# A change to a kernel

A Trainium2 kernel in Tile. Each change is traced through the code before it is run; then its result is given, and at the end why.

## The inputs

From the reference program:

~~~python
D_MODEL = 1024
BATCH = 1
SEQ = 1024
DEPTH = 1
FOX_HEADS = 8
FOX_HEAD_DIM = 64
FOX_WIDTH = FOX_HEADS * FOX_HEAD_DIM
RET_HEADS = 4
RET_HEAD_DIM = 128
RET_WIDTH = RET_HEADS * RET_HEAD_DIM
MIX_WIDTH = FOX_WIDTH + RET_WIDTH
D_FF = 4 * D_MODEL
Q_BLOCK = 128
RET_CHUNK = 128
ROPE_BASE = 10000.0
EPS = 1e-6
N_MOD = 6
IN_COLS = 4 * FOX_WIDTH + FOX_HEADS + 4 * RET_WIDTH
kernel_name = "hybrid_fox_retention_adaln_block"
_drawn_inputs = setup_inputs
def setup_inputs(seed: int = 0) -> dict:
    key = jax.random.key(seed)
    ks = jax.random.split(key, 16)
    nrm = jax.random.normal
    f32 = jnp.float32
    return {
        "x": nrm(ks[0], (BATCH, SEQ, D_MODEL), f32),
        "c": nrm(ks[1], (BATCH, D_MODEL), f32),
        "w_ada": nrm(ks[2], (DEPTH, D_MODEL, N_MOD * D_MODEL), f32) * (0.5 * D_MODEL ** -0.5),
        "b_ada": nrm(ks[3], (DEPTH, N_MOD * D_MODEL), f32) * 0.02,
        "w_in": nrm(ks[4], (DEPTH, D_MODEL, IN_COLS), f32) * D_MODEL ** -0.5,
        "b_forget": 2.0 + 0.5 * nrm(ks[5], (DEPTH, FOX_HEADS), f32),
        "q_norm_gain": 1.0 + 0.05 * nrm(ks[6], (DEPTH, FOX_HEAD_DIM), f32),
        "k_norm_gain": 1.0 + 0.05 * nrm(ks[7], (DEPTH, FOX_HEAD_DIM), f32),
        "fox_out_gain": 1.0 + 0.05 * nrm(ks[8], (DEPTH, FOX_HEADS, FOX_HEAD_DIM), f32),
        "ret_out_gain": 1.0 + 0.05 * nrm(ks[9], (DEPTH, RET_HEADS, RET_HEAD_DIM), f32),
        "w_out": nrm(ks[10], (DEPTH, MIX_WIDTH, D_MODEL), f32) * MIX_WIDTH ** -0.5,
        "w_mlp_in": nrm(ks[11], (DEPTH, D_MODEL, D_FF), f32) * D_MODEL ** -0.5,
        "w_mlp_out": nrm(ks[12], (DEPTH, D_FF, D_MODEL), f32) * D_FF ** -0.5,
    }
def setup_inputs(seed=0):
    import zlib
    import numpy as np
    out = dict(_drawn_inputs(seed))
    spreads = {}
    factors = {'b_forget': 2.821,
     'q_norm_gain': 8.0,
     'k_norm_gain': 8.0,
     'fox_out_gain': 8.0,
     'ret_out_gain': 8.0}
    for name, (base, spread) in spreads.items():
        noise = np.random.default_rng([zlib.crc32(name.encode()), seed]).standard_normal(out[name].shape)
        drawn = base * np.exp(spread * noise) if base else spread * noise
        out[name] = __import__('jax').numpy.asarray(drawn.astype(out[name].dtype))
    for name, factor in factors.items():
        out[name] = (out[name] * factor).astype(out[name].dtype)
    return out
~~~

## The kernel

This version passes the check below. Parts that the changes do not touch are left out, as marked.

~~~python
import math
from contextlib import ExitStack
import numpy as np
import concourse.bass as bass
import concourse.tile as tile
from concourse import mybir
from concourse.masks import make_identity
from concourse._compat import with_exitstack
F32 = mybir.dt.float32
F32R = mybir.dt.float32r
AF = mybir.ActivationFunctionType
ALU = mybir.AluOpType
AX = mybir.AxisListType
PSUM = bass.MemoryType.PSUM
DRAM = bass.MemoryType.DRAM
P = 128
S = 1024
D = 1024
NT = S // P
NK = D // P
FH, FD = 8, 64
RH, RD = 4, 128
FW = FH * FD
RW = RH * RD
DFF = 4 * D
EPS = 1e-6
OFF_FL = 4 * FW
OFF_R = OFF_FL + FH
CH = 512
NEG = -3.0e38
GAMMA = [1.0 - 2.0 ** (-5.0 - h) for h in range(RH)]
def _log1p_coefs(deg=10):
    k = np.arange(200)
    node = 0.5 + 0.5 * np.cos(np.pi * (k + 0.5) / 200)
    p = np.polynomial.chebyshev.Chebyshev.fit(node, np.log1p(node) / node, deg, domain=[0, 1])
    return [float(v) for v in p.convert(kind=np.polynomial.Polynomial).coef]
# ... lines 37 to 56 left out
):
    nc = tc.nc
    V, A, G, T, Q = nc.vector, nc.scalar, nc.gpsimd, nc.tensor, nc.sync
    cp = ctx.enter_context(tc.tile_pool(name="cp", bufs=1))
    wp = ctx.enter_context(tc.tile_pool(name="wp", bufs=1))
    dp = ctx.enter_context(tc.tile_pool(name="dp", bufs=1, space=DRAM))
    def tagged(tag, bufs):
        def make(shape, name, dt=F32):
            return wp.tile(shape, dt, tag=tag, name=name, bufs=bufs)
        return make
    s8 = tagged("s8", 18)
    mr = tagged("mr", 2)
# ... lines 69 to 73 left out
    def f32(ap):
        return ap.bitcast(F32)
    ident = cp.tile([P, P], F32, name="ident")
    make_identity(nc, ident)
    tri = cp.tile([P, P], F32, name="tri")
    G.memset(tri, 1.0)
    G.affine_select(out=tri, in_=tri, compare_op=ALU.is_ge, fill=0.0, base=0, pattern=[[1, P]], channel_multiplier=-1)
    sm = cp.tile([P, 210], F32, name="sm")
    used = [0]
    def cols(n):
        used[0] += n
        return sm[:, used[0] - n : used[0]]
# ... lines 86 to 94 left out
    def mod(m, k):
        return mcol[:, 8 * m + k : 8 * m + k + 1]
    rows_d = dp.tile([2, D], F32, name="rows_d")
    z_d = dp.tile([FH, S], F32, name="z_d")
    lf_d = dp.tile([FH, S], F32, name="lf_d")
    nc_d = dp.tile([FH, S], F32, name="nc_d")
    gf_d = dp.tile([S, FW], F32, name="gf_d")
    mixr_d = dp.tile([NT // 2, P, 4 * CH], F32, name="mixr_d")
    x2_d = [dp.tile([P, 2 * D], F32, name=f"x2_d{n}") for n in range(4)]
    u_d = [[dp.tile([P, 4 * CH], F32, name=f"u_d{q}{n}") for n in range(4)] for q in range(4)]
    wd_d = [[dp.tile([P, 4 * CH], F32, name=f"wd_d{q}{n}") for n in range(4)] for q in range(4)]
    def rsqrt_(ap, n):
        G.tensor_tensor(ap, ap, mhalf.to_broadcast([P, n]), op=ALU.pow)
    def split_w(raw_ap, h_ap, l_ap, eng=V):
        A.copy(h_ap, raw_ap)
        return eng.tensor_tensor(l_ap, raw_ap, f32(h_ap), op=ALU.subtract)
    px = ctx.enter_context(tc.tile_pool(name="px", bufs=1, space=PSUM))
    pT = ctx.enter_context(tc.tile_pool(name="pT", bufs=2, space=PSUM))
    pA = ctx.enter_context(tc.tile_pool(name="pA", bufs=1, space=PSUM))
    p1 = ExitStack()
    pb = p1.enter_context(tc.tile_pool(name="pb", bufs=4, space=PSUM))
    def xbank(name):
        return px.tile([P, CH], F32, tag="x", name=name)
    def bank(name):
        return pb.tile([P, CH], F32, tag="b", name=name)
    def tbank(name):
        return pT.tile([P, CH], F32, tag="T", name=name)
    def abank(name):
        return pA.tile([P, CH], F32, tag="A", name=name)
    turn = [tbank, tbank, abank]
    def rbank(name):
        turn.append(turn.pop(0))
        return turn[-1](name)
    wada_v = w_ada.rearrange("(p j) e -> p j e", j=8)
# ... lines 129 to 132 left out
    def load_ada_m(k):
        ada_m[k] = s8([P, 8, 2, P], f"wam{k}")
        for m in range(2):
            Q.dma_start(ada_m[k][:, :, m, :], wada_v[:, :, m * D + k * P : m * D + (k + 1) * P])
# ... lines 137 to 139 left out
    def load_x(g):
        xg[g] = s8([P, 2, D], f"x{g}")
        for i in range(2):
            Q.dma_start(xg[g][:, i, :], x_v[g][:, i, :])
    def load_first_w():
        wr = raw([P, 2, CH], "wr_first")
        Q.dma_start(wr, win_v[:, 0:2, OFF_R + 3 * RW : OFF_R + 4 * RW])
        early.append(wr)
    load_ada_m(0)
    load_x(0)
# ... lines 150 to 155 left out
    V.tensor_tensor(c_act, c_act, c_sb, op=ALU.mult)
# ... lines 157 to 161 left out
    def ada_sum(w):
        for j in range(2):
            V.tensor_scalar(w[:, j], w[:, j], c_act[:, j : j + 1], None, op0=ALU.mult)
        for j in range(2, 8):
            a = w[:, j % 2]
            V.scalar_tensor_tensor(a, w[:, j], c_act[:, j : j + 1], a, op0=ALU.mult, op1=ALU.add)
    def ada_cols(w, ms, k, n):
        ps = xbank(f"mps{ms[0]}_{k}")
        for i, m in enumerate(ms):
            for j in range(n):
                T.matmul(ps[:, i : i + 1], w[:, j, i, :], ones, start=(j == 0), stop=(j == n - 1))
        for i, m in enumerate(ms):
            V.tensor_tensor(mod(m, k), ps[:, i : i + 1], bT[:, 8 * m + k : 8 * m + k + 1], op=ALU.add)
    def ada_stages(m, k, n):
        w = (mr if n > 1 else ra)([P, 8, n * P], f"wa{m}_{k}")
        def load():
            at = m * D + k * P
            tc.keep_in_program_order(A.dma_start(w, wada_v[:, :, at : at + n * P]))
        def sums():
            tc.keep_in_program_order(V.tensor_scalar(w[:, 0], w[:, 0], c_act[:, 0:1], None, op0=ALU.mult))
            for j in range(1, 8):
                V.scalar_tensor_tensor(w[:, 0], w[:, j], c_act[:, j : j + 1], w[:, 0], op0=ALU.mult, op1=ALU.add)
        def cols_():
            ps = xbank(f"mps{m}_{k}")
            for i in range(n):
                T.matmul(ps[:, i : i + 1], w[:, 0, i * P : (i + 1) * P], ones, start=True, stop=True)
            at = slice(8 * m + k, 8 * m + k + n)
            V.tensor_tensor(mcol[:, at], ps[:, 0:n], bT[:, at], op=ALU.add)
        return load, sums, cols_
    def norm_x(t):
        xt = xg[t // 2][:, t % 2, :]
        rr = r_x[:, t : t + 1]
        A.activation(ra([P, D], f"xsq{t}"), xt, AF.Square, accum_out=rr)
        V.tensor_scalar(rr, rr, 1.0 / D, EPS, op0=ALU.mult, op1=ALU.add)
        rsqrt_(rr, 1)
        V.tensor_scalar(xt, xt, rr, None, op0=ALU.mult)
    hT = {}
    def make_hT(k, half):
# ... lines 200 to 208 left out
        for dst in (h32, ht[:, 0, hs]):
            A.activation(dst, tp, AF.Identity, bias=mod(0, k), scale=mod(1, k))
        V.tensor_tensor(ht[:, 1, hs], h32, f32(ht[:, 0, hs]), op=ALU.subtract)
    def load_win(k, col, name):
        wr = raw([P, 2, CH], f"wr_{name}_{k}")
        Q.dma_start(wr, win_v[:, k : k + 2, col : col + CH])
        return wr
    def proj_group(name, col, half, evac, hook=None, banks=None):
        toks = range(4 * half, 4 * half + 4)
        ps, wr = {}, None
        for k in range(NK):
# ... lines 220 to 225 left out
            for n, t in enumerate(toks):
# ... lines 227 to 229 left out
                hl = hT[k][:, 1, t * P : (t + 1) * P]
                T.matmul(ps[t], hh, ws[:, 0, :], start=(k == 0), stop=False)
                T.matmul(ps[t], hh, ws[:, 1, :], start=False, stop=False)
                T.matmul(ps[t], hl, ws[:, 0, :], start=False, stop=(k == NK - 1))
        for t in toks:
            evac(t, ps[t])
    def proj_block(name, col, evac, hook=None):
        for half in range(2):
            proj_group(name, col, half, evac, hook)
    def copy_out(t, dst, src):
        if t % 2 == 0:
            A.copy(dst, src)
        else:
            V.tensor_copy(dst, src)
    nat = {}
    def nat_tile(name, t):
        if (name, t // 4) not in nat:
            nat[name, t // 4] = s8([P, 4, CH], f"{name}{t // 4}")
        return nat[name, t // 4][:, t % 4, :]
    fox = {}
    def fox_tile(name, n):
        if (name, n) not in fox:
            fox[name, n] = s8([P, 2, NT, P], f"{name}{n}")
        return fox[name, n]
    def fox_pair_of(name, pr):
        return fox[name, pr // 2][:, pr % 2]
# ... lines 256 to 275 left out
    def evac_rope(name):
        def go(t, ps):
# ... lines 278 to 292 left out
            G.tensor_tensor(as_, dv, cs[:, t, 64:128].unsqueeze(1).to_broadcast([P, 2 * RH, 64]), op=ALU.mult)
            V.tensor_tensor(dv[:, 0::2, :], ac[:, 0::2, :], as_[:, 1::2, :], op=ALU.subtract)
            V.tensor_tensor(dv[:, 1::2, :], as_[:, 0::2, :], ac[:, 1::2, :], op=ALU.add)
        return go
    def pinned(dst, src):
        tc.keep_in_program_order(Q.dma_start(dst, src))
    def load_gain(g):
        t = f4([P, CH], f"gain_{g.tensor.name}")
        Q.dma_start(t, g.partition_broadcast(P))
        return t
    def evac_rg(t, ps):
        d = nat_tile("gr", t)
        A.activation(d, ps, AF.Sigmoid)
        V.tensor_tensor(d, ps, d, op=ALU.mult)
        G.tensor_tensor(d, d, tabs["ret"], op=ALU.mult)
    def evac_og(t, ps):
        sg = t2([P, CH], f"sgf{t}")
        A.activation(sg, ps, AF.Sigmoid)
        G.tensor_tensor(sg, sg, tabs["fox"], op=ALU.mult)
        Q.dma_start(gf_d[t * P : (t + 1) * P, :], sg)
    def forget_logits():
# ... lines 314 to 318 left out
        V.tensor_copy(wf, wfr)
        V.tensor_tensor(wf[:, :, 32:40], wfr[:, :, 0:8], f32(wf[:, :, 0:8]), op=ALU.subtract)
        zz = s8([P, 2, S], "zz")
        z, zl = zz[:, 0, :], zz[:, 1, :]
        for half in range(2):
            fp = bank(f"fp{half}")
            hs = slice(half * CH, (half + 1) * CH)
            for k in range(NK):
                T.matmul(fp[:40, :], wf[:, k, :], hT[k][:, 0, hs], start=(k == 0), stop=False)
                T.matmul(fp[:40, :], wf[:, k, :], hT[k][:, 1, hs], start=False, stop=(k == NK - 1))
            A.copy(zl[:FH, hs], fp[32:40, :])
            V.scalar_tensor_tensor(z[:FH, hs], fp[:FH, :], bfc[:FH, :], zl[:FH, hs], op0=ALU.add, op1=ALU.add)
        Q.dma_start(z_d, z[:FH, :])
    def log_gates():
        W = S // 16
# ... lines 334 to 337 left out
        V.tensor_scalar(zz, zz, 0.0, None, op0=ALU.min)
# ... lines 339 to 344 left out
        G.tensor_tensor(p_, p_, e, op=ALU.mult)
        G.tensor_tensor(p_, zz, p_, op=ALU.subtract)
        Q.dma_start(lf_d.rearrange("h (a w) -> (h a) w", w=W), p_)
    def forget_cumsum():
        cc = s8([P, 2, S], "cc")
        Q.dma_start(cc[:FH, 0, :], lf_d)
        V.tensor_tensor_scan(
            cc[:FH, 1, :], ones[:FH, :].to_broadcast([FH, S]), cc[:FH, 0, :], 0.0, op0=ALU.mult, op1=ALU.subtract
        )
        Q.dma_start(nc_d, cc[:FH, 1, :])
    mix_ret = {}
    def retention():
        st = None
        for ch in range(NT):
# ... lines 359 to 383 left out
            for r in range(RH):
                T.matmul(op[:, hd[r]], kT[:, hd[r]], v[:, hd[r]], start=True, stop=(ch == 0))
                if ch:
                    T.matmul(op[:, hd[r]], qT[:, hd[r]], st[:, hd[r]], start=False, stop=True)
            yield
            if ch + 1 < NT:
# ... lines 390 to 420 left out
            A.copy(mx[:, 0, :], mp)
            V.tensor_tensor(mx[:, 1, :], mp, f32(mx[:, 0, :]), op=ALU.subtract)
            if ch % 2:
                Q.dma_start(mixr_d[ch // 2], f32(mix_ret[ch // 2].rearrange("p c m e -> p (c m e)")))
# ... lines 425 to 428 left out
    def plan(at, n, d_sum, d_col):
        m, k = cols_left[0]
        del cols_left[:n]
        stages = []
        def begin():
            stages.extend(ada_stages(m, k, n))
            stages[0]()
        todo[at].append(begin)
        todo[at + d_sum].append(lambda: stages[1]())
        todo[at + d_col].insert(0, lambda: stages[2]())
    for n in range(10):
# ... lines 440 to 444 left out
    def ada_hook(k):
        for step in todo.pop(0) if todo else ():
            step()
    def ret_hook(n):
        def go(k):
            ada_hook(k)
            for _ in range(n):
                next(ret, None)
        return go
    def ahead(stage):
        def go(k):
            if k == 0:
                stage(0)
            if k + 1 < NK:
                stage(k + 1)
        return go
    def first_stage(k):
        if k + 4 < NK:
            load_ada_m(k + 4)
        if k in (4, 5):
            load_x(k - 2)
        if k == 6:
            tabs["ret"] = load_gain(ret_gain)
        ada_sum(ada_m[k])
        V.tensor_tensor(ada_m[k][:, 0], ada_m[k][:, 0], ada_m[k][:, 1], op=ALU.add)
        ada_cols(ada_m[k], [0, 1], k, 1)
        make_hT(k, 0)
# ... lines 472 to 491 left out
    def evac_rv(t, ps):
        copy_out(t, nat_tile("rv", t), ps)
# ... lines 494 to 501 left out
    ROWS = ((lo, hi), (hi, lo))
# ... lines 503 to 508 left out
    def prep_pair(pr):
        klt, kt, qt, wh = (s8([P, 2, S], f"{name}{pr}", dt) for name, dt in (("kl", F32R), ("kt", F32R), ("qt", F32R), ("wh", F32)))
        split = {}
        def part(name, half):
            if half:
                if name == "fk":
                    split[name] = ra([P, S], f"{name}H{pr}", F32R), klt[:, 0, :]
                else:
                    split[name] = wh[:, 1, :].bitcast(F32R), wh[:, 0, :].bitcast(F32R)
            hd, rest = split[name]
            tp = xbank(f"{name}p{pr}{half}")
            for i in range(4):
                T.transpose(tp[:, i * P : (i + 1) * P], fox_pair_of(name, pr)[:, half * 4 + i, :], ident)
            hs = slice(half * CH, (half + 1) * CH)
            if name == "fk":
                A.copy(hd[:, hs], tp)
                V.tensor_tensor(rest[:, hs], tp, f32(hd[:, hs]), op=ALU.subtract)
            else:
                A.activation(hd[:, hs], tp, AF.Identity, scale=qkg)
                V.scalar_tensor_tensor(rest[:, hs], tp, qkg, f32(hd[:, hs]), op0=ALU.mult, op1=ALU.subtract)
            if half:
                return
# ... lines 531 to 536 left out
            for n, (own, oth) in enumerate(ROWS):
                Q.dma_start(f32(qt[own, n, :]), f32(hd[own, :]))
                Q.dma_start(f32(qt[oth, n, :]), f32(rest[own, :]))
            for n in range(2):
                Q.dma_start(wh[:, n, :], nc_d[2 * pr + n, :].partition_broadcast(P))
        return (klt, kt, qt, wh), [lambda name=name, half=half: part(name, half) for name in ("fk", "fq") for half in (1, 0)]
    def first_pair(pr):
        klt, kt, qt, wh = (s8([P, 2, S], f"{name}{pr}", dt) for name, dt in (("kl", F32R), ("kt", F32R), ("qt", F32R), ("wh", F32)))
        rests = []
        for n in range(2):
            Q.dma_start(wh[:, n, :], nc_d[2 * pr + n, :].partition_broadcast(P))
        def part(name, half):
            tp = rbank(f"{name}p{pr}{half}")
            for i in range(4):
                T.transpose(tp[:, i * P : (i + 1) * P], fox_pair_of(name, pr)[:, half * 4 + i, :], ident)
            hs = slice(half * CH, (half + 1) * CH)
            if name == "fk":
                for n, (own, _) in enumerate(ROWS):
                    A.copy(kt[own, n, hs], tp[own, :])
                for n, (own, _) in enumerate(ROWS):
                    V.tensor_tensor(klt[own, n, hs], tp[own, :], f32(kt[own, n, hs]), op=ALU.subtract)
            else:
                if half:
                    rests.append(ra([P, S], f"fqL{pr}", F32R))
                for n, (own, _) in enumerate(ROWS):
                    A.activation(qt[own, n, hs], tp[own, :], AF.Identity, scale=qkg[own, :])
                for n, (own, _) in enumerate(ROWS):
                    V.scalar_tensor_tensor(
                        rests[0][own, hs], tp[own, :], qkg[own, :], f32(qt[own, n, hs]), op0=ALU.mult, op1=ALU.subtract
                    )
            if half:
                return
            for n, (own, oth) in enumerate(ROWS):
# ... lines 570 to 572 left out
                else:
                    Q.dma_start(f32(qt[oth, n, :]), f32(rests[0][own, :]))
        return (klt, kt, qt, wh), [lambda name=name, half=half: part(name, half) for name in ("fk", "fq") for half in (1, 0)]
    for _ in ret:
        pass
    parts = []
    def prep_hook(k):
        nonlocal ops
        ada_hook(k)
        if k == 0:
            ops, made = first_pair(0)
            parts.extend(made)
        elif k % 2 == 0:
            parts.pop(0)()
# ... lines 587 to 590 left out
    for n, m in enumerate((2, 5)):
# ... lines 592 to 595 left out
        Q.dma_start(rows_d[n, :].rearrange("(k p) -> k p", p=P), gs)
    for part in parts:
        part()
    p1.close()
    p2 = ExitStack()
    pS = p2.enter_context(tc.tile_pool(name="pS", bufs=2, space=PSUM))
    pV = p2.enter_context(tc.tile_pool(name="pV", bufs=2, space=PSUM))
    turn2 = [tbank, lambda name: pV.tile([P, CH], F32, tag="V", name=name)]
    def score_units(pr, i, ops, den, ps):
        klt, kt, qt, wh = ops
        W = (i + 1) * P
        dg = slice(i * P, W)
        mcs = [(nm2[n][:, i : i + 1], ma2[n][:, i % 4 : i % 4 + 1]) for n in range(2)]
        def unit(c0):
# ... lines 610 to 615 left out
            sp = [pS.tile([P, CH], F32, tag="S", name=f"S{pr}{n}{i}{c0}")[:, : c_.stop - c0] for n in range(2)]
            for n in range(2):
                T.matmul(sp[n], qt[:, n, dg], kt[:, n, c_], start=True, stop=False)
                T.matmul(sp[n], qt[:, n, dg], klt[:, n, c_], start=False, stop=True)
            for n in range(2):
                V.tensor_tensor_reduce(
# ... lines 622 to 629 left out
            def exps():
                for n in range(2):
                    A.activation(
                        ps[n][:, :W], ps[n][:, :W], AF.Exp, bias=mcs[n][0], scale=-1.0,
                        accum_out=den[:, 2 * i + n : 2 * i + n + 1],
                    )
# ... lines 636 to 640 left out
        def turned():
            for j in js:
                i0 = max(j - 2 * gg, 0)
                tp = turn2[j2 // 2 % 2](f"pt{pr}{gg}{j}").rearrange("p (n q) -> p n q", n=2)
                for n in range(2):
                    for i in range(i0, 2):
                        T.transpose(tp[:, n, i * P : (i + 1) * P], ps[i][n][:, j * P : (j + 1) * P], ident)
                pts[j] = r2([P, 2, 2 * P], f"pT{pr}{gg}{j}")
                (V.tensor_copy if j % 2 else A.copy)(pts[j][:, :, i0 * P :], tp[:, :, i0 * P :])
        def times():
            for j in js:
                i0 = max(j - 2 * gg, 0)
                at = slice(gg % 2 * 2 * P + i0 * P, (gg % 2 + 1) * 2 * P)
                for n, (own, _) in enumerate(ROWS):
                    T.matmul(
                        av[own, at],
                        fox_pair_of("fv", pr)[:, j, n * FD : (n + 1) * FD],
                        pts[j][:, n, i0 * P :],
                        start=(j == 0),
                        stop=(j == 2 * gg + 1),
                    )
        return turned, times
    def load_gate(pr):
        gt2[pr] = (raw if pr < 3 else ra)([P, NT, P], f"gt{pr}")
        Q.dma_start(gt2[pr], gf_d[:, pr * P : (pr + 1) * P].rearrange("(t p) d -> p t d", p=P))
    def finish_half(pr, g, av, den):
        gt = gt2[pr][:, 4 * g : 4 * g + 4, :]
        at = t2([P, CH], f"avT{pr}{g}")
# ... lines 669 to 673 left out
        V.scalar_tensor_tensor(dn, dn, EPS, dn, op0=ALU.mult, op1=ALU.mult)
        box = []
        def rows():
            nb = xbank(f"nb{pr}{g}")
            for i in range(4):
                T.transpose(nb[:, i * P : (i + 1) * P], at[:, i * P : (i + 1) * P], ident)
            box.append(nb)
            A.activation(o, nb, AF.Square)
            V.tensor_reduce(rr, ov, axis=AX.X, op=ALU.add)
            V.scalar_tensor_tensor(rr, rr, 1.0 / FD, dn, op0=ALU.mult, op1=ALU.add)
            rsqrt_(rr, 8)
        def norm():
            V.tensor_tensor(
                ov, box[0].rearrange("p (a d) -> p a d", d=FD), rr.unsqueeze(2).to_broadcast([P, 8, FD]), op=ALU.mult
            )
            G.tensor_tensor(o, o, gt.rearrange("p t d -> p (t d)"), op=ALU.mult)
        def turned():
            if mix_fox[pr] is None:
                mix_fox[pr] = s8([P, 2, S], f"mixf{pr}", F32R)
            mx = mix_fox[pr]
            tp = xbank(f"mtp{pr}{g}")
            for i in range(4):
                T.transpose(tp[:, i * P : (i + 1) * P], o[:, i * P : (i + 1) * P], ident)
            hs = slice(g * CH, (g + 1) * CH)
            A.copy(mx[:, 0, hs], tp)
            V.tensor_tensor(mx[:, 1, hs], tp, f32(mx[:, 0, hs]), op=ALU.subtract)
        return [rows, norm, None, turned]
    def reload_ret(g, make):
        mix_ret[g] = make([P, 2, 2, CH], f"mixr_{g}", F32R)
        Q.dma_start(f32(mix_ret[g].rearrange("p c m e -> p (c m e)")), mixr_d[g])
# ... lines 704 to 718 left out
    def first_scores(k):
        if k in (1, 2, 4, 5):
            exps = first.pop(0)()
            if exps:
                exps()
    proj_group("fv", 2 * FW, 1, evac_fox("fv"), first_scores, banks=[xbank, tbank, tbank, abank])
    LAG = 3
# ... lines 726 to 730 left out
    scores, values, waiting = [], [], None
    rnd = 0
    def open_step(pr, gg):
# ... lines 734 to 741 left out
        if (pr, gg) == (3, 2):
            reload_ret(0, s8)
            reload_ret(1, s8)
            for n in range(4):
                x2.append(s8([P, 2, D], f"x2_{n}"))
                Q.dma_start(x2[n], x_v[n])
        ps = p_of[pr, gg] = numerators(pr, gg)
        return [u for i in (1, 0) for u in score_units(pr, 2 * gg + i, ops, den2[pr % 2], ps[i])]
    def open_values(pr, gg):
        if gg % 2:
            av_of[pr, gg // 2] = abank(f"av{pr}{gg // 2}")
        return [(pr, gg, value_unit(pr, gg, p_of[pr, gg], av_of[pr, gg // 2], 2 * u), u == gg) for u in range(gg + 1)]
    nxt = exps = None
    ENG = mybir.EngineType
    load_gate(0)
    with tc.manual_schedule(engines={ENG.PE, ENG.Activation, ENG.DVE, ENG.Pool}):
        while ahead_s or scores or ahead_v or values or waiting or exps:
            if not values and ahead_v and ready.get(ahead_v[0], 1 << 30) <= rnd:
                values = open_values(*ahead_v.pop(0))
            if not scores and ahead_s:
                pr, gg = ahead_s[0]
                if pr == 0 or (pr - 1, gg) in done:
                    at_s = ahead_s.pop(0)
                    scores = open_step(*at_s)
            new = values.pop(0) if values else None
            if new:
                new[2][0]()
            if exps:
                exps = exps()
            if scores:
                exps = scores.pop(0)()
                if not scores:
                    ready[at_s] = rnd + LAG
            if later:
                piece = later.pop(0)
                if piece:
                    piece()
            if waiting:
                pr, gg, unit, end = waiting
                unit[1]()
                if end:
                    done.add((pr, gg))
                    if gg % 2 == 0:
                        later += finish_half(pr, gg // 2, av_of[pr, gg // 2], den2[pr % 2])
            waiting = new
            rnd += 1
    last = [p for p in later if p]
    reload_ret(2, mr)
    reload_ret(3, mr)
    p2.close()
    p3 = ExitStack()
    pb3 = p3.enter_context(tc.tile_pool(name="pb3", bufs=4, space=PSUM))
    turn3 = [lambda name: pb3.tile([P, CH], F32, tag="b3", name=name)] * 4 + [abank, xbank]
    def bank3(name):
        turn3.append(turn3.pop(0))
        return turn3[-1](name)
    gm = f4([P, D], "gm")
    Q.dma_start(gm, rows_d[0, :].partition_broadcast(P))
    wout_v = w_out.rearrange("(k p) e -> p k e", p=P)
    def x2_tok(t):
        return x2[t // 2][:, t % 2, :]
    def out_group(name, rows, nk, hf, toks, lhs, gate, hook=None):
        ps = {}
        wr = None
        cs_ = slice(hf * CH, (hf + 1) * CH)
        for kk in range(nk):
            if hook:
                hook(kk)
            if kk % 2 == 0:
                wr = raw([P, 2, CH], f"wr_{name}_{kk}")
                Q.dma_start(wr, rows(kk, cs_))
            w = wr[:, kk % 2, :]
            ws = f4([P, 2, CH], f"ws_{name}_{kk}", F32R)
            split_w(w, ws[:, 0, :], ws[:, 1, :])
            for n, t in enumerate(toks):
                if kk == 0:
                    ps[t] = bank3(f"po_{name}_{t}")
                lh, ll = lhs(kk, t)
                T.matmul(ps[t], lh, ws[:, 0, :], start=(kk == 0), stop=False)
                T.matmul(ps[t], lh, ws[:, 1, :], start=False, stop=False)
                T.matmul(ps[t], ll, ws[:, 0, :], start=False, stop=(kk == nk - 1))
        for t in toks:
            xs = x2_tok(t)[:, cs_]
            tmp = t2([P, CH], f"ga{name}{t}")
            V.tensor_tensor(tmp, ps[t], gate[:, cs_], op=ALU.mult)
            G.tensor_tensor(xs, tmp, xs, op=ALU.add)
    def mix_lhs(kk, t):
        if kk < 4:
            m = mix_ret[t // 2][:, t % 2]
            return m[:, 0, kk * P : (kk + 1) * P], m[:, 1, kk * P : (kk + 1) * P]
        m = mix_fox[kk - 4]
        return m[:, 0, t * P : (t + 1) * P], m[:, 1, t * P : (t + 1) * P]
    def wout_rows(kk, cs_):
        k = (kk + 4) % 8
        return wout_v[:, k : k + 2, cs_]
    h2r, h2 = {}, {}
    def h2_norm(t):
        xt = x2_tok(t)
        rr = r_x[:, t : t + 1]
        A.activation(ra([P, D], f"x2sq{t}"), xt, AF.Square, accum_out=rr)
        V.tensor_scalar(rr, rr, 1.0 / D, EPS, op0=ALU.mult, op1=ALU.add)
        rsqrt_(rr, 1)
        xn = [r2([P, CH], f"xn{t}{n}") for n in range(2)] if t < 5 else None
        if xn is None:
            v = s8([P, D], f"xn{t}")
            V.tensor_scalar(v, xt, rr, None, op0=ALU.mult)
            xn = [v[:, n * CH : (n + 1) * CH] for n in range(2)]
        else:
            for n in range(2):
                V.tensor_scalar(xn[n], xt[:, n * CH : (n + 1) * CH], rr, None, op0=ALU.mult)
        Q.dma_start(x2_d[t // 2][:, t % 2 * D : (t % 2 + 1) * D], xt)
        return xn
    def h2_turn(t, xn):
        half, cs_ = t // 4, slice(t % 4 * P, (t % 4 + 1) * P)
        for kq in range(2):
            tp = tbank(f"h2p{t}{kq}")
            for k in range(4):
                T.transpose(tp[:, k * P : (k + 1) * P], xn[kq][:, k * P : (k + 1) * P], ident)
            for k in range(4):
                dst, src_ = raw_of(f"r{half + 1}{kq + 1}")[:, k, cs_], tp[:, k * P : (k + 1) * P]
                sc, sh = mod(4, 4 * kq + k), mod(3, 4 * kq + k)
                if kq == 0:
                    A.activation(dst, src_, AF.Identity, bias=sh, scale=sc)
                else:
                    V.tensor_scalar(dst, src_, sc, sh, op0=ALU.mult, op1=ALU.add)
    def split_part(name, r, cs_):
        v = h2r[r][:, :, cs_]
        hh, hl = (part_of(name, part)[:, :, cs_] for part in range(2))
        A.copy(hh, v)
        V.tensor_tensor(hl, v, f32(hh), op=ALU.subtract)
    def make_h2(t):
        h2_turn(t, h2_norm(t))
        if t < 4:
            for kq in range(2):
                split_part(f"A1{kq + 1}", f"r1{kq + 1}", slice(t * P, (t + 1) * P))
        else:
            make_s2(t)
    def make_s2(t):
        cs_ = slice(t % 4 * P, (t % 4 + 1) * P)
        r21, r22, r11 = (h2r[r][:, :, cs_] for r in ("r21", "r22", "r11"))
        V.tensor_tensor(r21, r22, r21, op=ALU.add)
        V.tensor_tensor(r11, r21, r11, op=ALU.subtract)
        split_part("S2", "r11", cs_)
    def raw_of(name):
        if name not in h2r:
            h2r[name] = s8([P, 4, CH], f"h2{name}")
        return h2r[name]
    def part_of(name, part):
        if (name, part) not in h2:
            h2[name, part] = s8([P, 4, CH], f"h2{name}{part}", F32R)
        return h2[name, part]
    allt = list(range(NT))
    LO, HI = allt[:5], allt[5:]
    def finish_hook(kk):
        if last:
            last.pop(0)()
    def h2_hook(kk):
        if kk < 5:
            make_h2(kk)
    out_group("woA0", wout_rows, NK, 0, LO, mix_lhs, gm, finish_hook)
    out_group("woA1", wout_rows, NK, 1, LO, mix_lhs, gm)
    out_group("woB0", wout_rows, NK, 0, HI, mix_lhs, gm, h2_hook)
    out_group("woB1", wout_rows, NK, 1, HI, mix_lhs, gm)
    upper = [xbank, abank, tbank, tbank]
    lower = [lambda name: pb3.tile([P, CH], F32, tag="b3", name=name)] * 4
    wup_v = w_up.rearrange("(k p) e -> p k e", p=P)
    wdn_v = w_down.rearrange("(k p) e -> p k e", p=P)
    NE = 8
    W2 = 2 * P
    stores, rest22 = [], []
    def pieces(w):
        return w if isinstance(w, list) else [w]
    def minus(dst, u, v):
        if any(isinstance(w, list) for w in (dst, u, v)):
            dst, u, v = (w if isinstance(w, list) else [w[:, 0:2], w[:, 2:4]] for w in (dst, u, v))
        for a, b, c_ in zip(pieces(dst), pieces(u), pieces(v)):
            V.tensor_tensor(a, b, c_, op=ALU.subtract)
    class Eighth:
        def __init__(self, e):
            self.e = e
            self.make = (lower if e % 2 == 0 else upper)
            self.b, self.split, self.c12 = {}, {}, None
        def load(self, names):
            for name, make in (("11", raw), ("21", f4), ("12", f4), ("22", f4)):
                if name in names:
                    r, c_ = int(name[0]) - 1, int(name[1]) - 1
                    if self.e == 1 and name == "22":
                        w = self.halves(name)
                    else:
                        w = make([P, 4, W2], f"wu{self.e}_{name}")
                    self.b[name] = w
                    at = self.e * CH + c_ * W2
                    n = 4 // len(pieces(w))
                    for i, v in enumerate(pieces(w)):
                        Q.dma_start(v, wup_v[:, 4 * r + n * i : 4 * r + n * i + n, at : at + W2])
        def halves(self, name):
            return [r2([P, 2, W2], f"wu{self.e}_{name}{i}") for i in range(2)]
        def halve(self, name):
            s = self.split[name] = mr([P, 2, 4, W2], f"wu{self.e}s{name}", F32R)
            w = pieces(self.b[name])
            n = 4 // len(w)
            for i, v in enumerate(w):
                r = split_w(v, s[:, 0, n * i : n * i + n], s[:, 1, n * i : n * i + n])
            if name == "22" and self.e > 1:
                rest22[:] = [r]
        def product(self, left, name, banks, first):
            if name not in self.split:
                self.halve(name)
            s = self.split.pop(name)
            for f in range(2):
                for k in range(4):
                    for m, (pw, ph) in enumerate(((0, 0), (0, 1), (1, 0))):
                        T.matmul(
                            banks[f],
                            s[:, pw, k, f * P : (f + 1) * P],
                            h2[left, ph][:, k, :],
                            start=(first and k == 0 and m == 0),
                            stop=(k == 3 and m == 2),
                            skip_group_check=not first,
                        )
        def square(self, st, f):
            if self.e < 2 and st is not self.c12:
                A.activation(st[:, f], st[:, f], AF.Relu)
                A.activation(st[:, f], st[:, f], AF.Square)
            else:
                V.scalar_tensor_tensor(st[:, f], st[:, f], 0.0, st[:, f], op0=ALU.max, op1=ALU.mult)
        def put(self, n, st):
            at = self.e % 2 * 2 * CH
            stores.append(lambda: Q.dma_start(u_d[self.e // 2][n][:, at : at + 2 * CH], st.rearrange("p f c -> p (f c)")))
        def one(self):
            self.X = [self.make[f](f"X{self.e}_{f}") for f in range(2)]
            self.product("A11", "11", self.X, True)
            self.ua = s8([P, 2, 2, CH], f"ua{self.e}")
            self.c11, self.c22 = self.ua[:, 0], self.ua[:, 1]
            for f in range(2):
                A.copy(self.c11[:, f], self.X[f])
        def two(self):
            Y = [self.make[2 + f](f"Y{self.e}_{f}") for f in range(2)]
            self.product("A12", "21", Y, True)
            self.Y = Y
            if self.e > 1:
                self.tees()
                self.end_two()
        def end_two(self):
            for f in range(2):
                self.last = V.tensor_tensor(self.c11[:, f], self.Y[f], self.c11[:, f], op=ALU.add)
                self.square(self.c11, f)
            self.put(0, self.c11)
        def tees(self):
            b = self.b
            V.tensor_tensor(b["12"], b["12"], b["11"], op=ALU.subtract)
            b["2"] = self.halves("2") if self.e == 1 else ra([P, 4, W2], f"wt{self.e}")
            if rest22:
                with tc.issue_after(rest22[0].ins):
                    minus(b["2"], b["22"], b["12"])
            else:
                minus(b["2"], b["22"], b["12"])
        def six(self):
            self.product("S2", "2", self.X, False)
            self.ub = s8([P, 2, 2, CH], f"ub{self.e}")
            self.c12, self.c21 = self.ub[:, 0], self.ub[:, 1]
            for f in range(2):
                A.copy(self.c12[:, f], self.X[f])
            if self.e > 1:
                self.more_tees()
        def more_tees(self):
            b = self.b
            minus(b["11"], b["2"], b["11"])
            minus(b["21"], b["21"], b["2"])
        def five(self):
            self.Z = [self.make[2 + f](f"Z{self.e}_{f}") for f in range(2)]
            self.product("S1", "12", self.Z, True)
            for f in range(2):
                A.copy(self.c22[:, f], self.Z[f])
        def seven(self):
            self.product("S3", "11", self.X, False)
            for f in range(2):
                V.tensor_tensor(self.c22[:, f], self.X[f], self.c22[:, f], op=ALU.add)
                self.square(self.c22, f)
            self.put(3, self.c22)
        def three(self):
            self.product("S4", "22", self.Z, False)
            for f in range(2):
                V.tensor_tensor(self.c12[:, f], self.Z[f], self.c12[:, f], op=ALU.add)
                self.square(self.c12, f)
            self.put(1, self.c12)
        def four(self):
            self.product("A22", "21", self.X, False)
            for f in range(2):
                A.activation(self.c21[:, f], self.X[f], AF.Relu)
                V.scalar_tensor_tensor(self.c21[:, f], self.X[f], 0.0, self.c21[:, f], op0=ALU.max, op1=ALU.mult)
                V.tensor_tensor(self.c21[:, f], self.c21[:, f], self.c22[:, f], op=ALU.add)
            self.put(2, self.c21)
    gf, wg = [], []
    def gate_load(n):
        if not gf:
            for hf in range(2):
                gf.append(t2([P, CH], f"gf{hf}"))
                Q.dma_start(gf[hf], rows_d[1, hf * CH : (hf + 1) * CH].partition_broadcast(P))
            t = s8([P, 2, 2, CH], "wg")
            wg.extend([t[:, i, hf] for hf in range(2)] for i in range(2))
            wg.extend([r2([P, CH], f"wg{i}{hf}") for hf in range(2)] for i in range(2))
        for hf in range(2):
            Q.dma_start(wg[n % 4][hf], wdn_v[:, n, hf * CH : (hf + 1) * CH])
    def gate_times(n):
        w = wg[n % 4]
        for hf in range(2):
            G.tensor_tensor(w[hf], w[hf], gf[hf], op=ALU.mult)
        if n % 4 < 2:
            G.tensor_tensor(w[1], w[1], w[0], op=ALU.subtract)
    def gate_store(n):
        e, c_, f = n // 4, n // 2 % 2, n % 2
        at = (e % 2 * 2 + f) * CH
        for hf in range(2):
            Q.dma_start(wd_d[e // 2][2 * c_ + hf][:, at : at + CH], wg[n % 4][hf])
    eighths = [Eighth(e) for e in range(NE)]
    e0, e1 = eighths[:2]
    whole = slice(0, CH)
    steps = [lambda e=e, n=n: getattr(eighths[e], n)() for n in ("six", "five", "seven", "three", "four") for e in range(2)]
    for e in range(2, NE):
        steps += [lambda e=e, n=n: getattr(eighths[e], n)() for n in ("one", "two", "six", "five", "seven", "three", "four")]
    side = [[] for _ in range(len(steps) + 4)]
    for n in range(32):
        at = 12 + n
        for d, what in ((0, gate_load), (1, gate_times), (2, gate_store)):
            side[at + d].append(lambda what=what, n=n: what(n))
    for e in range(2, NE):
        at = 4 if e == 2 else 10 + 7 * (e - 3)
        side[at].append(lambda e=e: eighths[e].load(("11", "21", "12")))
        at = 7 if e == 2 else 10 + 7 * (e - 3) + 4
        side[at].append(lambda e=e: eighths[e].load(("22",)))
    e0.load(("11", "21"))
    e0.halve("11")
    e0.halve("21")
    e1.load(("11", "21"))
    xn = {t: h2_norm(t) for t in HI}
    ENG = mybir.EngineType
    for e in (e0, e1):
        e.load(("12", "22"))
    with tc.manual_schedule(engines={ENG.PE, ENG.Activation, ENG.DVE}):
        e0.one()
        h2_turn(HI[0], xn[HI[0]])
        make_s2(HI[0])
        e1.halve("11")
        e0.two()
        h2_turn(HI[1], xn[HI[1]])
        make_s2(HI[1])
        e1.halve("21")
        e0.tees()
        e1.one()
        h2_turn(HI[2], xn[HI[2]])
        make_s2(HI[2])
        e1.two()
        e0.halve("2")
        e1.tees()
        split_part("S1", "r21", whole)
        e1.halve("2")
        e0.end_two()
        e1.end_two()
    for name in ("A22", "S3", "S4"):
        for part in range(2):
            part_of(name, part)
    r21, r22, r12, r11 = (h2r[r] for r in ("r21", "r22", "r12", "r11"))
    V.tensor_tensor(r21, r22, r11, op=ALU.subtract)
    with tc.issue_after(e1.last.ins):
        e0.more_tees()
        e1.more_tees()
    split_part("S3", "r21", whole)
    V.tensor_tensor(r12, r12, r11, op=ALU.subtract)
    split_part("S4", "r12", whole)
    split_part("A22", "r22", whole)
    with tc.manual_schedule(engines={ENG.SP}):
        for n, step in enumerate(steps):
            due = list(stores)
            stores.clear()
            step()
            for what in side[n] + due:
                what()
        for what in sum(side[len(steps) :], []) + stores:
            what()
    x2b = []
    for q in range(4):
        blk = {}
        def load(name):
            d, n = {"a11": (u_d, 0), "a12": (u_d, 1), "s1": (u_d, 2), "a22": (u_d, 3),
                    "b11": (wd_d, 0), "t1": (wd_d, 1), "b21": (wd_d, 2), "b22": (wd_d, 3)}[name]
            blk[name] = s8([P, 4, CH], f"{name}_{q}")
            Q.dma_start(blk[name].rearrange("p f c -> p (f c)"), d[q][n])
        def add(banks, half, hf, end=False):
            cs_ = slice(hf * CH, (hf + 1) * CH)
            for i in range(4):
                t = 4 * half + i
                xs = x2b[t // 2][:, t % 2, cs_]
                V.tensor_tensor(xs, banks[i], xs, op=ALU.add)
                if end and q == 3:
                    Q.dma_start(out[t * P : (t + 1) * P, cs_], xs)
        def product(n, av, bv, banks, first, odd):
            sa = [s8([P, 4, CH], f"sa{q}{n}{part}", F32R) for part in range(2)]
            split_w(av, sa[0], sa[1])
            if odd:
                sb = [[f4([P, 2, CH], f"sb{q}{n}{part}{g}", F32R) for g in range(2)] for part in range(2)]
                for g in range(2):
                    split_w(bv(g), sb[0][g], sb[1][g])
            else:
                sb = [mr([P, 4, CH], f"sb{q}{n}{part}", F32R) for part in range(2)]
                for g in range(2):
                    gg_ = slice(2 * g, 2 * g + 2)
                    split_w(bv(g), sb[0][:, gg_], sb[1][:, gg_])
                sb = [[s[:, 0:2], s[:, 2:4]] for s in sb]
            for i in range(4):
                ii = slice(i * P, (i + 1) * P)
                for a in range(4):
                    for m, (pa, pb_) in enumerate(((0, 0), (0, 1), (1, 0))):
                        T.matmul(
                            banks[i],
                            sa[pa][:, a, ii],
                            sb[pb_][a // 2][:, a % 2, :],
                            start=(first and a == 0 and m == 0),
                            stop=(a == 3 and m == 2),
                            skip_group_check=not first,
                        )
        def two(name):
            return lambda g: blk[name][:, 2 * g : 2 * g + 2]
        for name in ("a11", "b11", "t1", "b22", "a12", "b21"):
            load(name)
        def load_x2(n):
            x2b.append(s8([P, 2, D], f"x2b{n}"))
            Q.dma_start(x2b[n].rearrange("p i d -> p (i d)"), x2_d[n])
        t_two = [raw([P, 2, CH], f"wdt{q}{g}") for g in range(2)]
        for g in range(2):
            G.tensor_tensor(t_two[g], two("b22")(g), two("t1")(g), op=ALU.subtract)
        X = [lower[i](f"V{q}_{i}") for i in range(4)]
        product(1, blk["a11"], two("b11"), X, True, 0)
        if q == 0:
            load_x2(0)
            load_x2(1)
        load("s1")
        add(X, 0, 0)
        V.tensor_tensor(blk["a11"], blk["s1"], blk["a11"], op=ALU.subtract)
        Y = [upper[i](f"W{q}_{i}") for i in range(4)]
        product(2, blk["a12"], two("b21"), Y, True, 1)
        add(Y, 0, 0, True)
        for g in range(2):
            G.tensor_tensor(two("b11")(g), t_two[g], two("b11")(g), op=ALU.subtract)
            G.tensor_tensor(two("b21")(g), two("b21")(g), t_two[g], op=ALU.subtract)
        load("a22")
        if q == 0:
            load_x2(2)
            load_x2(3)
        product(6, blk["a11"], lambda g: t_two[g], X, False, 0)
        add(X, 0, 1)
        V.tensor_tensor(blk["a12"], blk["a12"], blk["a11"], op=ALU.subtract)
        Y = [upper[i](f"U{q}_{i}") for i in range(4)]
        product(5, blk["s1"], two("t1"), Y, True, 1)
        add(Y, 1, 1)
        V.tensor_tensor(blk["s1"], blk["a22"], blk["a11"], op=ALU.subtract)
        product(7, blk["s1"], two("b11"), X, False, 0)
        add(X, 1, 1, True)
        product(3, blk["a12"], two("b22"), Y, False, 1)
        add(Y, 0, 1, True)
        product(4, blk["a22"], two("b21"), X, False, 0)
        add(X, 1, 0, True)
    p3.close()
_INS = [
    "x", "c", "w_ada", "b_ada", "w_in", "b_forget", "q_norm_gain", "k_norm_gain",
    "fox_out_gain", "ret_out_gain", "w_out", "w_mlp_in", "w_mlp_out",
]
def _shape_constants():
    pos = np.arange(S, dtype=np.float32)
    inv = np.power(np.float32(10000.0), -np.arange(0, RD, 2, dtype=np.float32) / np.float32(RD)).astype(np.float32)
    ang = (pos[:, None] * inv[None, :]).astype(np.float32).astype(np.float64)
    rope = np.concatenate([np.cos(ang), np.sin(ang)], axis=1).astype(np.float32)
    n = np.arange(P, dtype=np.float64)[:, None]
    gam = np.array(GAMMA)[None, :]
    rconst = np.concatenate([RD**-0.5 * gam ** -(n + 1.0), EPS * gam ** (-2.0 * (n + 1.0)), gam**P + 0 * n], axis=1).astype(np.float32)
    return rope, rconst
def kernel(**inputs):
    import concourse.bacc as _bacc
    import concourse.tile as _tile
    from concourse.bass_utils import run_bass_kernel_spmd as _run
    nc = _bacc.Bacc("TRN2", target_bir_lowering=False, num_devices=1)
    arrays, args = {}, []
    def add(name, a):
        a = np.ascontiguousarray(a)
        arrays[f"in_{name}_dram"] = a
        args.append(nc.dram_tensor(f"in_{name}_dram", a.shape, mybir.dt.from_np(a.dtype), kind="ExternalInput").ap())
    for name in _INS:
        a = np.asarray(inputs[name])[0]
        if name in ("fox_out_gain", "ret_out_gain"):
            a = a.reshape(-1)
        add(name, a)
    rope, rconst = _shape_constants()
    add("rope", rope)
    add("rconst", rconst)
    args.append(nc.dram_tensor("out_0_dram", (S, D), F32, kind="ExternalOutput").ap())
    with _tile.TileContext(nc, schedule_with_timeline_sim=True) as tc:
        tile_block(tc, *args)
    r = _run(nc, [arrays], core_ids=[0])
    return r.results[0]["out_0_dram"].reshape(1, S, D)
~~~

## The check

Each version is built for the chip and then run in the instruction-level simulator with its race detector on. The run must end, and the outputs must be finite and agree with the reference within bounds. A version can fail by a data race, a semaphore race, a deadlock, NaN or inf, wrong values, a read of memory that it has not written, or a refusal by the build. The simulator fills memory that was never written with NaN and refuses most reads of bytes that still belong to an earlier tile. Tile gives a tile its slot at its first write; tiles of one tag take their slots in the order in which the code first writes them, while other ready work may be reordered; a deadlock over slots is found when the kernel is built.

## Change 1, to the kernel above

~~~diff
--- before.py
+++ after.py
@@ -942,6 +942,7 @@
             n = 4 // len(w)
             for i, v in enumerate(w):
                 r = split_w(v, s[:, 0, n * i : n * i + n], s[:, 1, n * i : n * i + n])
+            self.rest = r
             if name == "22" and self.e > 1:
                 rest22[:] = [r]
         def product(self, left, name, banks, first):
@@ -984,7 +985,7 @@
                 self.end_two()
         def end_two(self):
             for f in range(2):
-                self.last = V.tensor_tensor(self.c11[:, f], self.Y[f], self.c11[:, f], op=ALU.add)
+                V.tensor_tensor(self.c11[:, f], self.Y[f], self.c11[:, f], op=ALU.add)
                 self.square(self.c11, f)
             self.put(0, self.c11)
         def tees(self):
@@ -1102,14 +1103,19 @@
         for part in range(2):
             part_of(name, part)
     r21, r22, r12, r11 = (h2r[r] for r in ("r21", "r22", "r12", "r11"))
-    V.tensor_tensor(r21, r22, r11, op=ALU.subtract)
-    with tc.issue_after(e1.last.ins):
-        e0.more_tees()
-        e1.more_tees()
-    split_part("S3", "r21", whole)
-    V.tensor_tensor(r12, r12, r11, op=ALU.subtract)
-    split_part("S4", "r12", whole)
-    split_part("A22", "r22", whole)
+    def behind0():
+        with tc.issue_after(e0.rest.ins):
+            V.tensor_tensor(r21, r22, r11, op=ALU.subtract)
+            e0.more_tees()
+            split_part("S3", "r21", whole)
+    def behind1():
+        with tc.issue_after(e1.rest.ins):
+            e1.more_tees()
+            V.tensor_tensor(r12, r12, r11, op=ALU.subtract)
+            split_part("S4", "r12", whole)
+            split_part("A22", "r22", whole)
+    side[2].append(behind0)
+    side[3].append(behind1)
     with tc.manual_schedule(engines={ENG.SP}):
         for n, step in enumerate(steps):
             due = list(stores)
~~~

### Trace

1. The hunks, in order.
 - `halve`: `self.rest = r` keeps the last V subtract of the split. No instruction is added.
 - `end_two`: `self.last` is dropped. The V add is unchanged.
 - After the manual block: the subtract into `r21`, both `more_tees`, the split of S3, the subtract into `r12` and the splits of S4 and A22 move into `behind0` and `behind1`. These are appended to `side[2]` and `side[3]`. Tag touched: `s8` (18 slots), through S3, S4, A22 and indirectly `ub0`, `ub1`. Order edges now start from `e0.rest` and `e1.rest`.

2. The step order. `steps` begins with "six", "five", "seven", "three", "four", each for e = 0 and 1. Index 0 is e0.six, 1 is e1.six, 2 is e0.five, 3 is e1.five, 4 is e0.seven, 5 is e1.seven, 6 and 7 are three, 8 and 9 are four. The loop runs `step()` and then `for what in side[n] + due`. So `behind0` is traced after e0.five and `behind1` after e1.five.

3. Do the names hold the intended instruction? e0.five calls `product("S1", "12", ...)`. "12" is not in `self.split`, because only "11", "21" and "2" were halved before, so `halve("12")` runs and sets `e0.rest`. The same holds for e1 at index 3. Both attributes exist when the closures run. `self.last` was read only by the removed `issue_after(e1.last.ins)`, so no reader is left behind.

4. Are the values still right? `more_tees` computes `b["11"] = b["2"] - b["11"]` and `b["21"] = b["21"] - b["2"]`.
 - Readers before it: "2" was halved in the manual block for both eighths, and six multiplies from the split copy. five reads only "12".
 - Readers after it: seven halves "11" at index 4 for e0 and 5 for e1, after `side[2]` and `side[3]`. four halves "21" at 8 and 9.
 - `r21` is overwritten after `split_part("S1", "r21", whole)`, and that split is its last earlier reader. S3 is split before index 4, S4 before index 6, A22 before index 8.
 Every consumer is traced after its producer, so the dataflow gives the old numbers.

5. Can the order edges form a cycle? The edge goes from V instructions in each closure back to a V subtract already traced in five. That subtract needs `b["12"]` and an `mr` slot. With 2 `mr` slots, e0's "12" split needs an earlier split's matmuls done. Those splits are "2" of e0 and "2" of e1, read by the two sixes. The sixes read S2, already written. Nothing there waits for S3, S4 or A22, so the edges alone close no loop.

6. PSUM. six accumulates into X, and `A.copy(self.c12[:, f], self.X[f])` reads it. five takes Z from `make[2 + f]`. The moved work has no PSUM operand, so it adds no bank access.

7. The `s8` order. The calls of `part_of` for A22, S3 and S4 still stand before the closures, but a slot is given at the first write, not at `tile()`. Before the change, the first writes ran S3 high, S3 low, S4 high, S4 low, A22 high, A22 low, and then `ub0` and `ub1` from six. Now six of e0 writes `ub0` at index 0 and six of e1 writes `ub1` at index 1, so the order is ub0, ub1, S3, S3, S4, S4, A22, A22. The question is whether 18 slots still cover the live set.

8. The tiles live at the start of the step loop.
 - `h2` parts already written: A11, A12, S2, S1, two tiles each, 8 in all. e = 7 still reads them through one, two, six and five, so none can be released early.
 - Raw quarters r11, r12, r21, r22: 4.
 - `ua0`, `ua1`: 2, written by `A.copy(self.c11[:, f], ...)` in one.
 The sum is 14. `x2_0` to `x2_3` and the three `xn` tiles of tokens 5 to 7 can be gone by then, which is the most favourable case: the `x2` tiles end with h2_norm and its store, the `xn` tiles with h2_turn.

9. The old order in that count. S3 makes 16. r21 dies after its split and r11 after `r12 - r11`. S4 brings the count to 16 again, and r12 then dies: 15. A22 high gives 16 and A22 low 17, with r22 still held. r22 dies: 16. ub0 and ub1 make 18. The old order fits exactly.

10. The new order. 14 plus ub0 and ub1 is 16.
 - `split_part("S3", ...)`: both parts make 18. r21 has no further reader, so 17.
 - `V.tensor_tensor(r12, r12, r11, ...)` is the last reader of r11, so 16.
 - `split_part("S4", ...)`: 18. r12 is then released: 17.
 - `split_part("A22", "r22", whole)`: `A.copy(hh, v)` writes A22 high: 18.
 - `V.tensor_tensor(hl, v, f32(hh), op=ALU.subtract)` must give A22 low a slot, the 19th.

11. Can anything release a slot before that subtract? The 18 holders are A11, A12, S2, S1, S3, S4 (12), A22 high (13), ua0, ua1 (15), ub0, ub1 (17) and r22 (18).
 - r22 is the `v` operand of the waiting subtract, so its release needs that instruction to finish.
 - The h2 parts are read up to e = 7.
 - ua0 holds `c22`, which four of e0 reads in `V.tensor_tensor(self.c21[:, f], self.c21[:, f], self.c22[:, f], ...)`. ub0 holds `c21`, which four writes. four multiplies by `h2["A22", 1]`, the unwritten tile. ua1 and ub1 stand the same way at index 9.
 Every holder waits for A22 low, directly or through four. The cycle is closed.

12. Could reordering avoid it? Doing A22's low part ahead of ub0 or ub1 would free r22 in time, but tiles of one tag are first written in code order, and both ubs precede it. Running S3, S4 and A22 in another order is excluded by the same rule. The total of 19 does not depend on timing, because each release above was already taken at its earliest.

13. Weighing. Values, names and PSUM use hold. The fault is the `s8` pool: ub0 and ub1 now precede the last splits, and A22's low part needs a nineteenth slot while its own input occupies one. This is certain on every schedule and should be found when the kernel is built, before any run. The forecast is a deadlock over slots.

Verdict before the run: it deadlocks (chance of passing: 4 in 100).

### Result

The version deadlocked.

~~~text
DeadlockException: Deadlock detected!
Tile h2A221_6553 (needed by I-6691, InstTensorTensor from kernel.py::871) is waiting for a slot of tag 's8' of pool 'wp' (bufs=18); all of that tag's slots are held by h2A110_5922, h2A111_5923, h2A120_5926, h2A121_5927, h2A220_6552, h2S10_6530, h2S11_6531, h2S20_6109, h2S21_6110, h2S30_6554, h2S31_6555, h2S40_6556, h2S41_6557, h2r22_6102, ua0_6363, ua1_6471, ub0_6584, ub1_6613.
Tile wu2s11_6903 (needed by I-6904, InstTensorCopy from kernel.py::109) is waiting for a slot of tag 'mr' of pool 'wp' (bufs=2); all of that tag's slots are held by wu0s21_6833, wu1s21_6867.
If the tiles on a line above must be live at the same time, raise bufs= for their tag or give some of them another tag.
  line 1243, in kernel: with _tile.TileContext(nc, schedule_with_timeline_sim=True) as tc:
~~~

## Trying a fix

Step 10 found this: h2A221 is the nineteenth s8 tile beside the 18 listed, h2r22 among them. The mr line follows: four, reader of wu0s21 and wu1s21, needs h2A221. A22's low part must use r22's own slot, which keeps both closures where they are.

~~~diff
--- before.py
+++ after.py
@@ -1100,4 +1100,5 @@
         e0.end_two()
         e1.end_two()
+    h2["A22", 1] = h2r["r22"][:, :, :].bitcast(F32R)
     for name in ("A22", "S3", "S4"):
         for part in range(2):
~~~

The low subtract now overwrites r22 in place, after its A.copy and after r21 has read it, so the peak is 18 and ub0 and ub1 may stay first. Elementwise in-place subtraction keeps the values. The new risk is the build refusing an F32 tile viewed as F32R in a matmul; the kernel already writes through such views of wh. The exact fit of 18 leaves no spare slot, yet every release precedes its taker. Chance of passing: 85 in 100.

The patched version was refused by the build.

~~~text
DOES NOT COMPILE: [INTERNAL_ERROR] [NCC_INLA001] Unhandled exception with message: === BIR verification failed ===
Reason: Instruction output is consumed by FP32r matmult I-6836 but is not rounded to FP32r
Instruction: I-6103
Opcode: TensorScalarPtr
Instruction Source: (TensorScalarPtr: I-6103)Source Kernel "kernel:"File "kernel.py",line 866
Output index: 0
Argument AP:
Access Pattern: [[2048,128],[1,128]]
Offset: 0
Memory Location: {h2r22_6102}@SB<0,131040>(128x8192)#Internal DebugInfo: <h2r22_6102||[128, 4, 512]>
[cut]
~~~

### A second try, on top of the first

The slot deadlock is gone: the build got past Tile. The first try's cause holds, but its patch fell short. I-6103, from line 866, is h2_turn's V.tensor_scalar; it writes h2r22_6102 as F32. I-6836, a matmul, now reads that memory as F32R, so the output of I-6103 must be rounded to F32R. The message is cut after that. The view of wh was no precedent, since no matmul reads it. A22's low part therefore needs its own F32R tile, while r22 must be released before that tile's first write. The halves c21 of ub0 and ub1 are F32, exist after both sixes and stay unwritten until four. Together they hold 2 * 2 * CH = 2048 floats per partition, exactly r22. Copying r22 there and splitting from there adds no tile. The view is withdrawn.

~~~diff
--- before.py
+++ after.py
@@ -1100,5 +1100,4 @@
         e0.end_two()
         e1.end_two()
-    h2["A22", 1] = h2r["r22"][:, :, :].bitcast(F32R)
     for name in ("A22", "S3", "S4"):
         for part in range(2):
@@ -1115,5 +1114,9 @@
             V.tensor_tensor(r12, r12, r11, op=ALU.subtract)
             split_part("S4", "r12", whole)
-            split_part("A22", "r22", whole)
+            for i, e in enumerate((e0, e1)):
+                V.tensor_copy(e.c21, r22[:, 2 * i : 2 * i + 2])
+            for i, e in enumerate((e0, e1)):
+                at = slice(2 * i, 2 * i + 2)
+                split_w(e.c21, part_of("A22", 0)[:, at], part_of("A22", 1)[:, at])
     side[2].append(behind0)
     side[3].append(behind1)
~~~

After S4, 17 slots are held; the copies release r22, giving 16, and the two A22 parts make 18. The copies wait only for r22 and the ub tiles, whose sixes do not need A22. four overwrites c21 after the splits have read it, and put(1) stores only c12. The F32 copy is exact and both parts have only F32R writers. What remains is a later fault that the refusal hid, in scheduling or in the simulator. Chance of passing: 88 in 100.

The patched version passed the check.

The run confirms that 18 slots suffice with both closures kept; the patched version was not run on a chip. It cures the fault and gives up nothing of the change, but adds two V copies, and A22's split now goes through `ub0` and `ub1` in two pieces. That "no matmul reads" the view of `wh` holds for the printed lines; lines 531 to 536, left out, were assumed. The first try's "must use r22's own slot" was too strong: the passing patch gives A22's low part a slot of its own and empties r22 first. The copies also do not wait "only" for r22 and the `ub` tiles: the closure's `issue_after` orders them behind `e1.rest`, which does not need A22 either.

## Why change 1 failed

The rule is in the check: a tile takes its slot at its first write, in code order within a tag. A tile read by the instruction that waits for a slot cannot release its own. In the kernel before change 1 the splits stood ahead of the step loop, so r22 was gone before the two `ub` tiles took the last slots.

The refusal of the first try shows a second rule, in the build's verifier: a result that a V or A instruction computes into memory that an FP32r matmul reads must be written as F32R (this kernel's DMAs into `qt` through `f32` views pass), and an earlier F32 write of the same tile can be counted too. Here the low subtract overwrote r22 through the F32R view before the matmul, yet the verifier still named the older F32 write of `h2_turn`.

On a chip. The build stops while the instructions are being ordered, so no program exists and nothing reaches a chip.

The trace in hindsight. The forecast was right, and by the real cause. Step 10 decided it, with step 7 giving the new order of first writes; both hold. Recounted, the holders of step 11 are exactly those in the message, and step 9's old peak also recounts.

The result settles two open points: the `part_of` calls reserve no slot (step 7), and the `x2` and `xn` tiles were indeed gone (step 8). Step 5's order edges do not appear in the message, and the patched version passed with them in place. The second line, on `mr`, is a consequence of step 11 that the trace did not name.

To carry over. When a change moves first writes of a nearly full tag behind other first writes of that tag, recount the live tiles at each write in the new order, and include the input that a split still reads while its second output takes a slot.
